# A change to a kernel

A Trainium2 kernel in raw Bass. Each change is traced through the code before it is run; then its result is given, and at the end why.

## The inputs

From the reference program:

~~~python
D_MODEL = 1024
BATCH = 1
SEQ = 1024
DEPTH = 1
GRID_W = 64
NA_HEAD_DIM = 64
NA_WIDTH = D_MODEL // 2
NA_HEADS = NA_WIDTH // NA_HEAD_DIM
NA_WIN_ROWS = 8
NA_WIN_COLS = 16
LRU_WIDTH = D_MODEL // 2
LRU_BLOCKS = 8
LRU_BLOCK_W = LRU_WIDTH // LRU_BLOCKS
LRU_C = 8.0
CONV_W = 4
FNET_WIDTH = D_MODEL // 2
FNET_GROUPS = 4
FNET_GROUP_W = FNET_WIDTH // FNET_GROUPS
N_BRANCH = 3
IN_COLS = 3 * NA_WIDTH + 2 * LRU_WIDTH + FNET_WIDTH
N_EXPERTS = 32
N_EXPERT_GROUPS = 8
EXPERTS_PER_GROUP = N_EXPERTS // N_EXPERT_GROUPS
TOP_K = 2
D_EXPERT = D_MODEL // 2
MOE_BLOCK = 128
EPS = 1e-6
kernel_name = "hybrid_na_rglru_fnet_moe_encoder"
_drawn_inputs = setup_inputs
def setup_inputs(seed: int = 0) -> dict:
    key = jax.random.key(seed)
    ks = jax.random.split(key, 32)
    L, D = DEPTH, D_MODEL
    f32 = jnp.float32
    def nrm(k, shape, fan_in, s=1.0):
        return jax.random.normal(k, shape, f32) * (s * fan_in ** -0.5)
    def small(k, shape, s=0.02):
        return jax.random.normal(k, shape, f32) * s
    u_lam = jax.random.uniform(ks[16], (L, 2, LRU_WIDTH), f32, minval=0.9, maxval=0.999)
    a_lam = u_lam ** (1.0 / LRU_C)
    lru_lambda = jnp.log(a_lam) - jnp.log1p(-a_lam)
    return {
        "x": jax.random.normal(ks[0], (BATCH, SEQ, D), f32),
        "c": jax.random.normal(ks[1], (BATCH, D), f32),
        "ada_w": nrm(ks[2], (L, D, 6 * D), D, 0.5),
        "ada_b": small(ks[3], (L, 6 * D)),
        "norm_mix_g": 1.0 + small(ks[4], (L, D), 0.05),
        "norm_ffn_g": 1.0 + small(ks[5], (L, D), 0.05),
        "w_in": nrm(ks[6], (L, D, IN_COLS), D),
        "w_branch_gate": nrm(ks[7], (L, D, N_BRANCH * D), D),
        "b_branch_gate": small(ks[8], (L, N_BRANCH * D)),
        "na_rpb": small(ks[9], (L, NA_HEADS, 2 * NA_WIN_ROWS - 1, 2 * NA_WIN_COLS - 1), 0.1),
        "lru_conv_w": nrm(ks[10], (L, CONV_W, LRU_WIDTH), CONV_W),
        "lru_conv_b": small(ks[11], (L, LRU_WIDTH)),
        "lru_w_r": nrm(ks[12], (L, 2, LRU_BLOCKS, LRU_BLOCK_W, LRU_BLOCK_W), LRU_BLOCK_W),
        "lru_b_r": small(ks[13], (L, 2, LRU_WIDTH)),
        "lru_w_i": nrm(ks[14], (L, 2, LRU_BLOCKS, LRU_BLOCK_W, LRU_BLOCK_W), LRU_BLOCK_W),
        "lru_b_i": small(ks[15], (L, 2, LRU_WIDTH)),
        "lru_lambda": lru_lambda,
        "w_proj_na": nrm(ks[17], (L, NA_WIDTH, D), NA_WIDTH),
        "w_proj_lru": nrm(ks[18], (L, LRU_WIDTH, D), LRU_WIDTH),
        "w_proj_fnet": nrm(ks[19], (L, FNET_WIDTH, D), FNET_WIDTH),
        "w_out": nrm(ks[20], (L, D, D), D),
        "w_router": nrm(ks[21], (D, N_EXPERTS), D),
        "router_bias": small(ks[22], (N_EXPERTS,), 0.01),
        "w_exp_gate": nrm(ks[23], (L, N_EXPERTS, D, D_EXPERT), D),
        "w_exp_up": nrm(ks[24], (L, N_EXPERTS, D, D_EXPERT), D),
        "w_exp_down": nrm(ks[25], (L, N_EXPERTS, D_EXPERT, D), D_EXPERT),
        "final_g": 1.0 + small(ks[26], (D,), 0.05),
    }
def setup_inputs(seed=0):
    import zlib
    import numpy as np
    out = dict(_drawn_inputs(seed))
    spreads = {}
    factors = {'b_branch_gate': 5.615, 'na_rpb': 7.632, 'lru_b_r': 29.321, 'lru_b_i': 8.0}
    for name, (base, spread) in spreads.items():
        noise = np.random.default_rng([zlib.crc32(name.encode()), seed]).standard_normal(out[name].shape)
        drawn = base * np.exp(spread * noise) if base else spread * noise
        out[name] = __import__('jax').numpy.asarray(drawn.astype(out[name].dtype))
    for name, factor in factors.items():
        out[name] = (out[name] * factor).astype(out[name].dtype)
    return out
~~~

## The kernel

This version passes the check below. Parts that the changes do not touch are left out, as marked.

~~~python
import concourse.bass as bass
from concourse import mybir
from contextlib import ExitStack
import numpy as np
D = 1024
T = 1024
P = 128
TT = T // P
KC = D // P
HALF = 512
GRID_W, ROWS = 64, 16
DH = 64
HEADS = 8
PAIRS = HEADS // 2
# ... lines 15 to 21 stand in the diff
NE, NG, EPG = 32, 8, 4
FE = 512
FC = FE // P
CAP = 32
SHIFT = 5
PAIR = 2 * CAP
# ... lines 28 to 30 left out
QT = D // 4
# ... lines 32 to 41 stand in the diff
    def mark(self, ins):
        ins.then_inc(self.sem, 1)
        self.n += 1
    def sync(self):
        self.eng.wait_ge(self.sem, self.n if self.dyn is None else self.dyn + self.n)
# ... lines 47 to 57 left out
    return EPG * group_at(i % NG) + i // NG
# ... lines 59 to 71 stand in the diff
    ctx = ExitStack()
    with ctx:
        ctx.enter_context(nc.allow_non_contiguous_dma("small parameter vectors are laid channel-major"))
        base = (nc.sbuf_base + 63) // 64 * 64
        def at(name, kb, shape, dt=f32):
            return nc.alloc_sbuf_tensor_at(name, shape, dt, offset=base + int(kb * 1024))
        def sem(name):
            return ctx.enter_context(nc.semaphore(name))
# ... lines 80 to 85 left out
        u_hi = at("u_hi", 0, [P, KC, T], f32r)
        u_lo = at("u_lo", 32, [P, KC, T], f32r)
# ... lines 88 to 107 stand in the diff
        xc = at("xc", 156, [P, T])
# ... lines 109 to 120 left out
        part = at("part", 195, [P, HALF])
# ... lines 122 to 162 left out
        before = at("before", 186, [P, P])
# ... lines 164 to 172 left out
        def small(name, shape, dt=f32):
            n = 1
            for s in shape[1:]:
                n *= s
            t = at(name, cur[0], shape, dt)
            cur[0] += (n * 4 + 31) // 32 * 32 / 1024
            assert base + cur[0] * 1024 <= nc.sbuf_usable_end, name
            return t
        ident = small("ident", [P, P])
        cvec = small("cvec", [P, KC])
        cact = small("cact", [P, KC])
        ms = small("ms", [P, TT])
        rstd = small("rstd", [P, TT])
        mod_b = small("mod_b", [P, 2, KC])
# ... lines 187 to 195 stand in the diff
        lam = small("lam", [P, 2, BC])
        lam_t = small("lam_t", [P, 4, 2, BC])
        decay = small("decay", [P, 2, BC])
# ... lines 199 to 206 left out
        quarter_f = small("quarter_f", [P, 1])
        pair_w = small("pair_w", [P, 2, TT])
        pair_s = small("pair_s", [P, 2, TT], i32)
# ... lines 210 to 216 stand in the diff
        d_y = nc.dram_tensor("d_y", (NPAIR * PAIR, D), f32, kind="Internal").ap()
# ... lines 218 to 224 left out
        mod_read, ld_mod, ada_done, acc_ps, mrow_ready, st_mod = (sem(n) for n in ("mod_read", "ld_mod", "ada_done", "acc_ps", "mrow_ready", "st_mod"))
        xt_ps, xt_full, u_hi_ready, u_lo_even, u_lo_odd = (sem(n) for n in ("xt_ps", "xt_full", "u_hi_ready", "u_lo_even", "u_lo_odd"))
# ... lines 227 to 235 stand in the diff
        xc_ready, lru_ps, lru_read, lru_free, lru_sum, lru_act, lru_rad, lru_root, lru_done = (sem(n) for n in (
            "xc_ready", "lru_ps", "lru_read", "lru_free", "lru_sum", "lru_act", "lru_rad", "lru_root", "lru_done"))
        z_ps, z_copied, z_ready, f_ps, f_sin, f_done = (sem(n) for n in ("z_ps", "z_copied", "z_ready", "f_ps", "f_sin", "f_done"))
        ld_pr, pr_split, br_tmp_ready, br_ready = (sem(n) for n in ("ld_pr", "pr_split", "br_tmp_ready", "br_ready"))
        pr_ps, gated = sem("pr_ps"), sem("gated")
# ... lines 241 to 252 left out
        ld_xg, gu_ps, y_ps, st_y = ([sem(f"e_{n}{h}") for h in range(2)] for n in ("ld_xg", "gu_ps", "y_ps", "st_y"))
        xg_ps, xT_ready, silu_ready, act_ready, ht_ps, actT_ready, y_evac = (
            sem("e_" + n) for n in ("xg_ps", "xT", "silu", "act", "ht_ps", "actT", "y_evac"))
# ... lines 256 to 271 left out
                 "d": w_exp_down[0].rearrange("e (a p) n -> e p a n", p=P)}
# ... lines 273 to 294 stand in the diff
        def hold(eng):
# ... lines 296 to 298 left out
        def _(sp):
            def load_job(k, kind, ch):
                if k >= 2:
# ... lines 302 to 308 stand in the diff
            for b in range(4):
# ... lines 310 to 315 left out
            for t in range(TT):
# ... lines 317 to 330 stand in the diff
                    for side in range(2):
                        src = w[0, d].rearrange("(c s) i j -> s i c j", s=2)[side]
                        dst = bd[64 * side:64 * side + 64, (2 * g + d) * BC:(2 * g + d + 1) * BC, 64 * side:64 * side + 64]
                        sp.dma_start(dst, src).then_inc(ld_bd, 16)
            sp.dma_start(chan[:], k_chan).then_inc(ld_chan, 16)
            sp.dma_start(t_nyq[:], k_nyq).then_inc(ld_chan, 16)
# ... lines 337 to 357 stand in the diff
                    sp.dma_start(wo[0][:], wo_v[:, :, HF[0]]).then_inc(ld_wo[0], 16)
# ... lines 359 to 426 left out
        def _(pool):
# ... lines 428 to 438 left out
            def split(k, par, need, wait_half, raw=None):
                pool.wait_ge(ld_w[par], need)
                if wait_half is not None:
                    pool.wait_ge(job_half, wait_half)
                hold(pool)
                raw = w_raw[par] if raw is None else raw
                ch(pool.tensor_copy(w_hi[par][:], raw[:]))
                pool.tensor_tensor(w_lo[par][:], raw[:], w_hi[par][:].bitcast(f32), SUB).then_inc(w_split, 1)
            pool.memset(rpb_pad[:], 0.0).then_inc(rpb_set, 1)
# ... lines 448 to 452 left out
            for n in range(1, 2 * KC, 2):
# ... lines 454 to 479 stand in the diff
                pool.wait_ge(job_evac, 2 * (GATE0 - BC + 1 + cc))
                pool.tensor_tensor(yr, lx[:, 0, cc, :], yr, MUL).then_inc(lru_done, 1)
# ... lines 482 to 537 left out
            for t in range(TT):
                if t >= YBUF:
                    pool.wait_ge(fin_ready_x, t - YBUF + 1)
                for k, y in enumerate((y0, y1)):
                    pool.indirect_dma_start(out=y[t % YBUF][:], out_offset=None, in_=d_y,
# ... lines 543 to 549 stand in the diff
                    b = 2 * v + h
                    pe.wait_ge(ld_ada[b % 3], 16 * (b // 3 + 1))
                    for i in range(KC // 2):
                        kc = h * (KC // 2) + i
                        for j in range(P // QUAD):
                            last = pe.matmul(ps[QUAD * j:QUAD * (j + 1), 2 * v, 0:2 * P], crep[:, kc, :],
# ... lines 556 to 571 left out
            def job_half_mms(k, par, h, need_split, need_evac):
                def gen():
                    if h == 0:
                        pe.wait_ge(w_split, need_split)
                    if need_evac is not None:
                        pe.wait_ge(job_evac, need_evac)
                    n = 0
                    for kc in range(KC):
                        for a, b in ((w_hi, u_hi), (w_hi, u_lo), (w_lo, u_hi)):
                            n += 1
                            ins = pe.matmul(ps[:, 5 + h, :], a[par][:, kc, :], b[:, kc, HF[h]], start=(n == 1), stop=(n == MM))
                            if n == MM:
                                ins.then_inc(job_half, 1)
                            yield
                return gen()
            def run(gen, n=10 ** 9):
                for _ in range(n):
# ... lines 589 to 597 stand in the diff
                if n < 2 * KC:
# ... lines 599 to 644 left out
            for cc in range(BC):
# ... lines 646 to 650 left out
                channel_dft(cc, 1)
# ... lines 652 to 705 stand in the diff
                        if g == 0:
                            pe.wait_ge(job_evac, 2 * (PRO + PER * hp) + 2)
                        transpose_v(g)
                run(fg)
# ... lines 710 to 801 left out
            for i in range(NE):
# ... lines 803 to 806 left out
                with pe.Fori(ends[i - 1] if i else 1, ends[i]) as p:
# ... lines 808 to 821 left out
                    for h in range(2):
                        pe.wait_ge(actT_ready, p * 2 + h)
                        pe.wait_ge(y_evac, p * 2 + h)
                        down(h, i)
# ... lines 826 to 832 stand in the diff
            def squares(t):
                sc.wait_ge(ld_x[t], 16)
                ch(sc.activation(junk[:], xn[:, t, :], ACT.Square, accum_out=ms[:, t:t + 1]))
            def roots(th):
                half = slice(4 * th, 4 * th + 4)
                sc.activation(rstd[:, half], ms[:, half], ACT.Copy).then_inc(ms_ready, 1)
# ... lines 839 to 852 left out
            sc.activation(lam_t[:, 1], lam_t[:, 0], ACT.Exp, scale=-1.0).then_inc(lam_act, 1)
            sc.wait_ge(lam_in, 2)
            sc.activation(lam_t[:, 3], lam_t[:, 2], ACT.Ln).then_inc(lam_act, 1)
# ... lines 856 to 863 stand in the diff
            flat = lambda a: a.rearrange("p a b -> p (a b)")
            def lru_factors(cc, d):
# ... lines 866 to 877 left out
                sc.activation(t_a[:], t_a[:], ACT.Tanh, scale=dec, bias=dec).then_inc(lru_act, 1)
# ... lines 879 to 881 left out
            for k in range(2):
                for h in range(2):
# ... lines 884 to 890 stand in the diff
# ... lines 891 to 893 left out
                for i, bank in enumerate((4, 7)):
                    ins = sc.activation(flat(z[:, 0, 2 * i:2 * i + 2, :]), ps[:, bank, :], ACT.Copy)
                ins.then_inc(z_copied, 1)
# ... lines 897 to 901 left out
                sc.activation(sin_part[:], ps[:, 7, :], ACT.Copy).then_inc(f_sin, 1)
                lru_roots(cc, 1)
                first_evac(k + 1, 1)
# ... lines 905 to 939 stand in the diff
            sc.wait_ge(lru_done, 4)
            sc.wait_ge(f_done, 4)
            for h in range(2):
                sc.wait_ge(st_y[h], 16)
# ... lines 944 to 1007 left out
            for t in range(TT + 1):
# ... lines 1009 to 1012 left out
                if t:
                    m = t - 1
                    sc.wait_ge(fin_ready_x, m + 1)
                    sc.activation(junk2[:], x1[:, m, :], ACT.Square, accum_out=ms2[:, m:m + 1]).then_inc(fin_ms, 1)
                    sc.wait_ge(fin_root, 2 * m + 1)
                    sc.activation(ms2[:, m:m + 1], rstd2[:, m:m + 1], ACT.Sqrt).then_inc(fin_root, 1)
# ... lines 1019 to 1025 stand in the diff
            def normalise(th):
                half = slice(4 * th, 4 * th + 4)
                dve.wait_ge(ms_ready, 2 * th + 1)
                dve.tensor_scalar(rstd[:, half], rstd[:, half], 1.0 / D, EPS, MUL, ADD).then_inc(ms_ready, 1)
# ... lines 1030 to 1080 left out
            ch.mark(dve.tensor_scalar(lru_b[:], lru_b[:], 0.5, None, MUL))
            ch(dve.tensor_scalar(decay2[:], decay[:], -8.0, None, MUL))
# ... lines 1083 to 1097 stand in the diff
                ch(dve.tensor_scalar(o[:], xr, conv_w[:, 2, cc:cc + 1], conv_b[:, cc:cc + 1], MUL, ADD))
                ch(dve.scalar_tensor_tensor(o[:, 2:], xr[:, :T - 2], conv_w[:, 0, cc:cc + 1], o[:, 2:], MUL, ADD))
                ch(dve.scalar_tensor_tensor(o[:, 1:], xr[:, :T - 1], conv_w[:, 1, cc:cc + 1], o[:, 1:], MUL, ADD))
                dve.scalar_tensor_tensor(o[:, :T - 1], xr[:, 1:], conv_w[:, 3, cc:cc + 1], o[:, :T - 1], MUL, ADD).then_inc(xc_ready, 1)
# ... lines 1102 to 1137 left out
            for cc in range(BC):
# ... lines 1139 to 1142 left out
                if cc + 1 < BC:
# ... lines 1144 to 1201 stand in the diff
            for b in range(3):
                if b:
                    dve.wait_ge(pr_ps, 2 * KC * b + PR_PRIME)
# ... lines 1205 to 1335 left out
                ch(dve.tensor_reduce(top, t3("slot"), AX.X, ALU.max))
# ... lines 1337 to 1394 left out
_INS = ["x", "c", "ada_w", "ada_b", "norm_mix_g", "norm_ffn_g", "w_in", "w_branch_gate", "b_branch_gate",
        "na_rpb", "lru_conv_w", "lru_conv_b", "lru_w_r", "lru_b_r", "lru_w_i", "lru_b_i", "lru_lambda",
# ... lines 1397 to 1405 stand in the diff
    pos = 2 * np.pi * (np.outer(t, k) % T) / T
# ... lines 1407 to 1413 stand in the diff
        "k_sin": f(np.sin(pos) / np.sqrt(T)),
        "k_nyq": f(np.broadcast_to(((-1.0) ** j)[:, None] / np.sqrt(T), (P, TT // 2))),
# ... lines 1416 to 1432 left out
~~~

## The check

Each version is built for the chip and then run in the instruction-level simulator with its race detector on. The run must end, and the outputs must be finite and agree with the reference within bounds. A version can fail by a data race, a semaphore race, a deadlock, NaN or inf, wrong values, a read of memory that it has not written, or a refusal by the build. The simulator fills memory that was never written with NaN and refuses most reads of bytes that still belong to an earlier tile. The race detector takes semaphore waits and drains, with what follows from them, as order. Queue order serves between TensorE's matmuls and transposes, except in the row-tile case below; on another engine it does not order a compute instruction's write after an earlier compute instruction's read, whatever the distance. It also counts as data races, when nothing orders them, two engines on one PSUM bank and 32-partition quadrant, reads included; two matmuls from different row tiles of one tiling mode into one bank and quadrant; and two Pool instructions in which different Q7 cores both read or both write the same 16 partitions, the cores being counted from each operand's start partition. A wait on an engine's compute instruction covers its earlier compute instructions. Most reads of SBUF or PSUM bytes last written under another tensor's name are refused, padding included.

## Change 1, to the kernel above

~~~diff
--- before.py
+++ after.py
@@ -15,7 +15,18 @@
 WIN_R, WIN_C = 8, 16
 NREL = 2 * WIN_R - 1
 RELC = 2 * WIN_C - 1
-RPAD = 128
+QR, QC = 8, 16
+KR, KW = 12, 32
+KEYS = KR * KW
+KT = KEYS // P
+CBLK = GRID_W // QC
+UNITS = ROWS // QR * CBLK
+COL0 = (0, 8, 24, 32)
+KIND = (0, 1, 1, 2)
+KINDS = 3
+SETS = ROWS // QR * KINDS
+PADR = NREL + 2 * (QR - 1) - 6
+PADC = 64
 BW = 512
 BC = BW // P
 GROUPS = 4
@@ -32,10 +43,7 @@
 EPS = 1e-6
 NEG = -1e30
 YBUF = 4
-PRIME = 2
 QUAD = 32
-def done(n):
-    return n + 1 + PRIME
 class Chain:
     def __init__(self, eng, sem):
         self.eng, self.sem, self.n, self.dyn = eng, sem, 0, None
@@ -59,13 +67,19 @@
 def matrix_at(i, w):
     m = 3 * i + "gud".index(w)
     return m % RING, 16 * (m // RING + 1)
-def band(r):
-    return min(max(r - WIN_R // 2, 0), ROWS - WIN_R)
+def place(u):
+    hp, r = divmod(u, UNITS)
+    return (hp,) + divmod(r, CBLK)
+def bias_set(u):
+    hp, half, c = place(u)
+    return (hp * 2 + half) * KINDS + KIND[c]
+def last_unit(n):
+    return n // KINDS * CBLK + (0, 2, 3)[n % KINDS]
 def build(nc, x, c, ada_w, ada_b, norm_mix_g, norm_ffn_g, w_in, w_branch_gate, b_branch_gate,
           na_rpb, lru_conv_w, lru_conv_b, lru_w_r, lru_b_r, lru_w_i, lru_b_i, lru_lambda,
           w_proj_na, w_proj_lru, w_proj_fnet, w_out, w_router, router_bias,
           w_exp_gate, w_exp_up, w_exp_down, final_g,
-          k_ident, k_window, k_before, k_chan, k_cos, k_sin, k_nyq, out):
+          k_ident, k_colmask, k_rowmask, k_before, k_chan, k_cos, k_sin, k_nyq, out):
     f32, f32r, i32, bf16 = mybir.dt.float32, mybir.dt.float32r, mybir.dt.int32, mybir.dt.bfloat16
     ALU, ACT, AX = mybir.AluOpType, mybir.ActivationFunctionType, mybir.AxisListType
     ADD, SUB, MUL = ALU.add, ALU.subtract, ALU.mult
@@ -88,20 +102,19 @@
         u_full = [at(f"u_full{i}", kb, [P, HALF]) for i, kb in enumerate((64, 66, 76, 78))]
         y_na = at("y_na", 64, [P, BC, T])
         lx = at("lx", 80, [P, 3, BC, T])
-        qT = at("qT", 128, [P, 2, T])
+        qT = at("qT", 128, [P, 2, 2, CBLK, P])
         kT = at("kT", 136, [P, 2, T])
-        vT = at("vT", 144, [P, T])
-        vtok = at("vtok", 148, [P, 2, 15, P])
-        bias = at("bias", 163, [P, 2, NREL * GRID_W])
-        window = at("window", 170.5, [P, GRID_W])
+        vT = at("vT", 100, [P, CBLK, ROWS, KW])
+        prob = at("prob", 144, [P, 2, 2, KEYS])
+        probT = at("probT", 150, [P, 2, KT, P])
+        vtok = at("vtok", 153, [P, 2, 4 * CBLK, P])
+        bias = at("bias", 195, [P, 3, 2, KEYS])
         w_raw = [at(f"w_raw{i}", 171 + 4 * i, [P, KC, P]) for i in range(2)]
         w_hi = [at(f"w_hi{i}", 179 + 4 * i, [P, KC, P], f32r) for i in range(2)]
         w_lo = [at(f"w_lo{i}", 187 + 4 * i, [P, KC, P], f32r) for i in range(2)]
-        prob = [at(f"prob{i}", 195 + 2 * i, [P, HALF]) for i in range(2)]
-        probT = [at(f"probT{i}", 199 + 2 * i, [P, 4, P]) for i in range(2)]
-        q_bd = [at(f"q_bd{i}", 203 + 0.5 * i, [P, P]) for i in range(2)]
-        o_bd = [at(f"o_bd{i}", 204 + 0.5 * i, [P, P]) for i in range(2)]
-        rpb_pad = at("rpb_pad", 195, [HEADS * NREL, RPAD])
+        rpb_pad = at("rpb_pad", 204, [4 * PADR, 2, PADC])
+        table = at("table", 100, [4 * PADR, KINDS * QC, KW])
+        colmask = at("colmask", 106, [4 * PADR, KINDS * QC, KW])
         t_cos = at("t_cos", 128, [P, TT // 2, HALF])
         t_sin = at("t_sin", 136, [P, TT // 2, HALF])
         bd = at("bd", 148, [P, 16, P])
@@ -187,9 +200,10 @@
         norm_g = small("norm_g", [P, KC])
         modv = small("modv", [P, 2, KC])
         u_scale = small("u_scale", [P, KC])
-        nmax = small("nmax", [P, 2])
-        rsum = small("rsum", [P, 2])
-        rinv = small("rinv", [P, 2])
+        nmax = small("nmax", [P, 2, 2])
+        rsum = small("rsum", [P, 2, 2])
+        rinv = small("rinv", [P, 2, 2])
+        rowmask = small("rowmask", [P, 2, 2 * KR])
         conv_w = small("conv_w", [P, 4, BC])
         conv_b = small("conv_b", [P, BC])
         lru_b = small("lru_b", [P, 4, BC])
@@ -210,7 +224,7 @@
         starts = small("starts", [1, NE + 1], i32)
         zero_i = small("zero_i", [CAP, LIST], i32)
         ps = ctx.enter_context(nc.psum_tensor("ps", [P, 8, HALF], f32))
-        d_rpb = nc.dram_tensor("d_rpb", (HEADS * NREL, RPAD), f32, kind="Internal")
+        d_table = nc.dram_tensor("d_table", (HEADS, KINDS, QC, PADR, KW), f32, kind="Internal")
         d_mod = nc.dram_tensor("d_mod", (4, D), f32, kind="Internal").ap()
         d_u2 = nc.dram_tensor("d_u2", (T, D), f32, kind="Internal").ap()
         d_list = nc.dram_tensor("d_list", (CAP * LIST, 1), i32, kind="Internal").ap()
@@ -227,9 +241,10 @@
         ld_w = [sem(f"ld_w{i}") for i in range(2)]
         w_split, job_half, job_evac = sem("w_split"), sem("job_half"), sem("job_evac")
         vt_ps, vt_evac = sem("vt_ps"), sem("vt_evac")
-        q_staged, s_ps, s_biased, p_ready, pt_ps, pt_ready, o_ps, o_ready, ot_ps, y_ready = (sem("at_" + n) for n in (
-            "q_staged", "s_ps", "s_biased", "p_ready", "pt_ps", "pt_ready", "o_ps", "o_ready", "ot_ps", "y_ready"))
-        rpb_set, rpb_in, rpb_out, bias_ready = (sem(n) for n in ("rpb_set", "rpb_in", "rpb_out", "bias_ready"))
+        s_ps, s_biased, p_exp, p_ready, pt_ps, pt_ready, o_ps, y_ready = (sem("at_" + n) for n in (
+            "s_ps", "s_biased", "p_exp", "p_ready", "pt_ps", "pt_ready", "o_ps", "y_ready"))
+        rpb_set, rpb_in, ld_mask, table_set, st_table, bias_ready = (sem(n) for n in (
+            "rpb_set", "rpb_in", "ld_mask", "table_set", "st_table", "bias_ready"))
         ld_bias = sem("ld_bias")
         bd_zero, ld_bd, ld_chan, ld_dft = sem("bd_zero"), sem("ld_bd"), sem("ld_chan"), sem("ld_dft")
         lam_act, lam_in, decay_ready = (sem(n) for n in ("lam_act", "lam_in", "decay_ready"))
@@ -273,22 +288,25 @@
         u2_rows = d_u2.rearrange("t (q n) -> (t q) n", q=4)
         u2_d = d_u2.rearrange("(t p) d -> p t d", p=P)
         Q, K, V, XR, YR, FR = range(6)
-        FIRST_JOBS = [(XR, 0), (FR, 0), (XR, 1), (FR, 1), (XR, 2), (FR, 2), (XR, 3), (FR, 3), (V, 0), (YR, 0), (Q, 0), (K, 0)]
-        FILL = [[(kind, hp + 1) for kind in (V, Q, K)] for hp in range(PAIRS - 1)] + [[(YR, ch) for ch in range(1, BC)]]
+        FIRST_JOBS = [(XR, 0), (FR, 0), (XR, 1), (FR, 1), (XR, 2), (FR, 2), (XR, 3), (FR, 3), (V, 0), (YR, 0), (K, 0), (Q, 0)]
+        FILL = [[(kind, hp + 1) for kind in (V, K, Q)] for hp in range(PAIRS - 1)] + [[(YR, ch) for ch in range(1, BC)]]
         PRO, PER = len(FIRST_JOBS), len(FILL[0])
         GATE0 = PRO + PER * PAIRS
         BRANCH = [0, 2 * D, D]
-        VT0 = 6
+        VT0 = 3
         XBANK = [4, 7, 0, 1]
         MM = 24
         HF = [slice(0, HALF), slice(HALF, T)]
-        BACK = [slice(63, None, -1), slice(127, 63, -1)]
-        def finish_unit(n_jobs, i, h):
-            return (MM * (2 * i + h + 1) - 1) // (n_jobs * 2 * MM // ROWS)
+        SHARE = 2 * MM * PER // UNITS
+        SBANK, TBANK, YBANK = (0, 2), (3, 4), 7
+        def finish_at(i, h):
+            u, n = divmod(MM * (2 * i + h + 1) - 1, SHARE)
+            return u, n // (SHARE // 2)
         GATED_PRIME = 4
         GATED_ALL = 6 * KC + GATED_PRIME
         PR_PRIME = 4
-        ATT_ALL = done(PAIRS * ROWS - 1)
+        ATT_ALL = PAIRS * UNITS
+        cells = lambda a: a.rearrange("p (r c) -> p r c", c=GRID_W)
         def half_of(a, half):
             n = a.shape[1] // 2
             return a[:, half * n:(half + 1) * n, :]
@@ -302,7 +320,7 @@
                     sp.wait_ge(w_split, k - 1)
                 cols = slice(kind * BW + ch * P, kind * BW + (ch + 1) * P)
                 sp.dma_start(w_raw[k % 2][:], w_in_v[:, :, cols]).then_inc(ld_w[k % 2], 16)
-            for dst, src in ((cvec[:], c[0].rearrange("(p c) -> p c", c=KC)), (ident[:], k_ident), (window[:], k_window),
+            for dst, src in ((cvec[:], c[0].rearrange("(p c) -> p c", c=KC)), (ident[:], k_ident), (rowmask[:], k_rowmask),
                              (mod_b[:], ada_b[0, :2 * D].rearrange("(v p c) -> p v c", v=2, c=KC)),
                              (norm_g[:], chan_major(norm_mix_g[0]))):
                 sp.dma_start(dst, src).then_inc(ld_const, 16)
@@ -317,14 +335,22 @@
                 sp.dma_start(xn[:, t, :], x_v[:, t, :]).then_inc(ld_x[t], 16)
             load_job(2, *FIRST_JOBS[2])
             sp.wait_ge(rpb_set, 1)
-            sp.dma_start(rpb_pad[:, 48:48 + RELC], na_rpb[0].rearrange("h r c -> (h r) c")).then_inc(rpb_in, 16)
-            sp.wait_ge(rpb_in, 16)
-            sp.dma_start(d_rpb.ap(), rpb_pad[:]).then_inc(rpb_out, 16)
-            def load_bias(hp):
+            for head in range(HEADS):
+                p0 = head % 4 * PADR + 4
+                sp.dma_start(rpb_pad[p0:p0 + NREL, head // 4, QC:QC + RELC], na_rpb[0, head]).then_inc(rpb_in, 16)
+            def store_table(g):
+                sp.wait_ge(table_set, g + 1)
+                for i in range(4):
+                    dst = d_table.ap()[4 * g + i].rearrange("k i r c -> r (k i) c")
+                    sp.dma_start(dst, table[i * PADR:(i + 1) * PADR]).then_inc(st_table, 16)
+            def load_bias(n):
+                if n >= 3:
+                    sp.wait_ge(s_biased, 2 * (last_unit(n - 3) + 1))
+                hp, half, kind = n // SETS, n // KINDS % 2, n % KINDS
                 for side in range(2):
-                    src = bass.AP(d_rpb, ((2 * hp + side) * NREL) * RPAD, [[1, GRID_W], [RPAD, NREL], [1, GRID_W]])
-                    dst = bias[64 * side:64 * side + 64, hp % 2, :].rearrange("p (r c) -> p r c", r=NREL)
-                    sp.dma_start(dst, src).then_inc(ld_bias, 16)
+                    first = (((2 * hp + side) * KINDS + kind) * QC * PADR + 4 * (1 - half)) * KW
+                    src = bass.AP(d_table, first, [[KW, QR], [PADR * KW, QC], [1, KEYS]])
+                    sp.dma_start(bias[:, n % 3, side, :], src).then_inc(ld_bias, 16)
             sp.wait_ge(bd_zero, 1)
             for g, w in enumerate((lru_w_r, lru_w_i)):
                 for d in range(2):
@@ -337,21 +363,37 @@
             sp.wait_ge(ada_used, 4)
             sp.dma_start(t_cos[:], k_cos.rearrange("(t p) n -> p t n", p=P)).then_inc(ld_dft, 16)
             sp.dma_start(t_sin[:], k_sin.rearrange("(t p) n -> p t n", p=P)).then_inc(ld_dft, 16)
-            sp.wait_ge(rpb_out, 16)
-            load_bias(0)
-            for k in range(3, PRO):
+            load_job(3, *FIRST_JOBS[3])
+            sp.wait_ge(xt_ps, 2 * KC)
+            sp.dma_start(colmask[:].rearrange("p a b -> p (a b)"), k_colmask.partition_broadcast(4 * PADR)).then_inc(ld_mask, 16)
+            for k in range(4, PRO):
                 load_job(k, *FIRST_JOBS[k])
+                if k < 6:
+                    store_table(k - 4)
+            jobs = [job for pair_jobs in FILL for job in pair_jobs]
+            load_job(PRO, *jobs[0])
+            load_job(PRO + 1, *jobs[1])
+            sp.wait_ge(f_done, 4)
+            for h in range(2):
+                sp.wait_ge(st_y[h], 16)
+            sp.wait_ge(st_table, 16 * HEADS)
+            for n in range(3):
+                load_bias(n)
+            load_job(PRO + 2, *jobs[2])
             for hp in range(PAIRS):
-                for i, job in enumerate(FILL[hp]):
-                    load_job(PRO + PER * hp + i, *job)
-                if hp == PAIRS - 1:
-                    break
-                sp.wait_ge(bias_ready, hp + 1)
-                if hp:
-                    sp.wait_ge(s_biased, done(ROWS * hp - 1))
-                else:
-                    sp.wait_ge(f_done, 4)
-                load_bias(hp + 1)
+                n, i = SETS * hp, PER * (hp + 1)
+                more = hp < PAIRS - 1
+                load_bias(n + 3)
+                if more:
+                    load_job(PRO + i, *jobs[i])
+                load_bias(n + 4)
+                load_bias(n + 5)
+                if more:
+                    load_job(PRO + i + 1, *jobs[i + 1])
+                    load_bias(n + 6)
+                    load_bias(n + 7)
+                    load_job(PRO + i + 2, *jobs[i + 2])
+                    load_bias(n + 8)
             for b in range(3):
                 if b == 2:
                     sp.wait_ge(pr_ps, 2 * KC + PR_PRIME)
@@ -454,26 +496,55 @@
                 kc, th = n % KC, n // KC
                 pool.wait_ge(u_hi_ready, n + 1)
                 pool.tensor_tensor(u_lo[:, kc, HF[th]], u_full[n % 4][:], u_hi[:, kc, HF[th]].bitcast(f32), SUB).then_inc(u_lo_odd, 1)
-            def mask_bias(sl, need):
-                pool.wait_ge(ld_bias, need)
-                b3 = bias[:, sl, :].rearrange("p (r c) -> p r c", c=GRID_W)
-                win = window[:].unsqueeze(1).to_broadcast([P, NREL, GRID_W])
-                pool.tensor_tensor(b3, b3, win, ADD).then_inc(bias_ready, 1)
+            def build_table(g):
+                if g:
+                    pool.wait_ge(st_table, 16 * 4)
+                for kind in range(KINDS):
+                    v = rpb_pad[:, g, QC - 8 * kind:QC - 8 * kind + KW]
+                    shifted = bass.AP(v.tensor, v.offset, [v.ap[0], [1, QC], [1, KW]])
+                    own = slice(kind * QC, (kind + 1) * QC)
+                    ins = pool.tensor_tensor(table[:, own, :], shifted, colmask[:, own, :], ADD)
+                    if kind == KINDS - 1:
+                        ins.then_inc(table_set, 1)
+                    else:
+                        ch.mark(ins)
+            def mask_bias(n):
+                pool.wait_ge(ld_bias, 32 * (n + 1))
+                b3 = bias[:, n % 3].rearrange("p h (r c) -> p (h r) c", c=KW)
+                rows = rowmask[:, n // KINDS % 2, :].unsqueeze(2).to_broadcast([P, 2 * KR, KW])
+                pool.tensor_tensor(b3, b3, rows, ADD).then_inc(bias_ready, 1)
             pool.wait_ge(ld_const, 16 * 5)
             split(2, 0, 32, 2)
-            mask_bias(0, 32)
+            pool.wait_ge(rpb_in, 16 * HEADS)
+            pool.wait_ge(ld_mask, 16)
+            build_table(0)
             pool.wait_ge(zero_set, 1)
             spare = (NPAIR - NE) // 2 * PAIR
             for h in range(2):
                 rows = d_y[NE * PAIR + spare * h:NE * PAIR + spare * (h + 1), :].rearrange("(p k) (a n) -> p (k a) n", p=P, n=2 * P)
                 pool.dma_start(rows, zero_row[:].unsqueeze(1).to_broadcast([P, spare * D // P // (2 * P), 2 * P])).then_inc(st_y[h], 16)
-            for k in range(3, PRO):
+            def split_job(k):
                 split(k, k % 2, 16 * (k // 2 + 1), 2 * k - 2)
+            split_job(3)
+            build_table(1)
+            for k in range(4, PRO):
+                split_job(k)
+            for n in range(3):
+                mask_bias(n)
+            split_job(PRO)
+            split_job(PRO + 1)
             for hp in range(PAIRS):
-                for k in range(PRO + PER * hp, PRO + PER * (hp + 1)):
-                    split(k, k % 2, 16 * (k // 2 + 1), 2 * k - 2)
+                n, k = SETS * hp, PRO + PER * hp
+                mask_bias(n + 3)
+                mask_bias(n + 4)
+                split_job(k + 2)
+                mask_bias(n + 5)
                 if hp < PAIRS - 1:
-                    mask_bias((hp + 1) % 2, hp * 32 + 64)
+                    mask_bias(n + 6)
+                    split_job(k + 3)
+                    mask_bias(n + 7)
+                    mask_bias(n + 8)
+                    split_job(k + 4)
             pool.wait_ge(lru_sum, BC)
             for cc in range(BC - 1):
                 yr = lx[:, 1, cc, :]
@@ -543,7 +614,7 @@
                                             in_offset=bass.IndirectOffsetOnAxis(ap=pair_s[:, k, t:t + 1], axis=0)).then_inc(ld_y[t % YBUF], 16)
         @block.tensor
         def _(pe):
-            for s_, n_ in ((s_ps, PRIME), (pt_ps, PRIME), (o_ps, PRIME), (ot_ps, PRIME), (pr_ps, PR_PRIME), (acc_ps, 1), (gu_ps[1], 1), (y_ps[1], 1), (xg_ps, 1), (ht_ps, 1)):
+            for s_, n_ in ((pr_ps, PR_PRIME), (acc_ps, 1), (gu_ps[1], 1), (y_ps[1], 1), (xg_ps, 1), (ht_ps, 1)):
                 pe.sem_inc(s_, n_)
             def mod_vector(v):
                 for h in range(2):
@@ -589,9 +660,9 @@
                     if next(gen, "end") == "end":
                         return
             def transpose_v(g):
-                for i in range(4 * g, min(4 * g + 4, 15)):
-                    t0 = i * P if i < 8 else (i - 8) * P + GRID_W
-                    last = pe.transpose(ps[:, 1, (i % 4) * P:(i % 4 + 1) * P], vT[:, t0:t0 + P], ident[:])
+                for c in range(CBLK):
+                    src = vT[:, c, 4 * g:4 * g + 4, :].rearrange("p r k -> p (r k)")
+                    last = pe.transpose(ps[:, 1, c * P:(c + 1) * P], src, ident[:])
                 last.then_inc(vt_ps, 1)
             first_job = [job_half_mms(0, 0, h, 1, None) for h in range(2)]
             for n in range(2 * KC + 6):
@@ -652,54 +723,59 @@
                 half_job(2 * cc + 3, 0)
                 position_dft(cc)
                 half_job(2 * cc + 3, 1)
+            def scores(u):
+                hp, half, c = place(u)
+                if c == 0:
+                    pe.wait_ge(job_evac, 2 * (PRO + PER * hp) - 1 + half)
+                pe.wait_ge(s_biased, 2 * u)
+                for h in range(2):
+                    own = slice(DH * h, DH * (h + 1))
+                    keys = cells(kT[own, hp % 2])[:, 4 * half:4 * half + KR, COL0[c]:COL0[c] + KW]
+                    pe.matmul(ps[:, SBANK[h], 0:KEYS], qT[own, hp % 2, half, c, :], keys, start=True, stop=True).then_inc(s_ps, 1)
             pe.wait_ge(lru_read, 2 * BC)
-            for g in range(4):
+            for g in range(3):
                 half_job(2 * BC + 2 + g // 2, g % 2)
                 if g:
                     pe.wait_ge(vt_evac, g)
+                else:
+                    pe.wait_ge(f_done, 4)
                 transpose_v(g)
-            def scores(hp_k, r, u):
-                pe.wait_ge(q_staged, done(u))
-                pe.wait_ge(s_biased, done(u - 1))
-                rs = band(r) * GRID_W
-                rhs = kT[:, hp_k, rs:rs + HALF]
-                pe.matmul(ps[:, 0, :], q_bd[r % 2][:], rhs, start=True, stop=True).then_inc(s_ps, 1)
-            pe.wait_ge(job_evac, 2 * PRO)
-            scores(0, 0, 0)
-            pe.wait_ge(f_done, 4)
+            last_job = job_half_mms(PRO - 1, (PRO - 1) % 2, 1, PRO, 2 * (PRO - 1))
+            run(last_job, MM // 4)
+            pe.wait_ge(vt_evac, 3)
+            transpose_v(3)
+            scores(0)
+            run(last_job)
             def pair(hp):
-                par = hp % 2
-                nxt = (hp + 1) % 2
                 more = hp < PAIRS - 1
-                share = 2 * MM * PER // ROWS
                 def fill():
                     for k in range(PRO + PER * hp, PRO + PER * (hp + 1)):
                         for h in range(2):
                             yield from job_half_mms(k, k % 2, h, k + 1, 2 * k + h - 1)
                 fg = fill()
-                for r in range(ROWS):
-                    u = hp * ROWS + r
-                    if r < ROWS - 1:
-                        scores(par, r + 1, u + 1)
-                    elif more:
-                        scores(nxt, 0, u + 1)
-                    pe.wait_ge(p_ready, done(u))
-                    pe.wait_ge(pt_ready, done(u - 2))
-                    for i in range(4):
-                        last = pe.transpose(ps[:, 2 + 5 * (r % 2), i * P:(i + 1) * P], prob[r % 2][:, i * P:(i + 1) * P], ident[:])
-                    last.then_inc(pt_ps, 1)
-                    run(fg, share // 2)
-                    pe.wait_ge(pt_ready, done(u))
-                    pe.wait_ge(o_ready, done(u - 1))
-                    t0 = band(r) // 2 if band(r) % 2 == 0 else 8 + band(r) // 2
-                    for i in range(4):
-                        rhs = vtok[:, par, t0 + i, :]
-                        last = pe.matmul(ps[:, 3, 0:P], probT[r % 2][:, i, :], rhs, start=(i == 0), stop=(i == 3))
+                for r in range(UNITS):
+                    u = hp * UNITS + r
+                    _, half, c = place(u)
+                    if u + 1 < PAIRS * UNITS:
+                        scores(u + 1)
+                    pe.wait_ge(pt_ready, 2 * u)
+                    for h in range(2):
+                        pe.wait_ge(p_ready, 2 * u + h + 1)
+                        for i in range(KT):
+                            last = pe.transpose(ps[:, TBANK[h], i * P:(i + 1) * P], prob[:, u % 2, h, i * P:(i + 1) * P], ident[:])
+                        last.then_inc(pt_ps, 1)
+                    run(fg, SHARE // 2)
+                    pe.wait_ge(pt_ready, 2 * u + 2)
+                    if u >= 2:
+                        pe.wait_ge(y_ready, u - 1)
+                    cols = slice(u % 2 * P, (u % 2 + 1) * P)
+                    for i in range(KT):
+                        for h in range(2):
+                            own = slice(DH * h, DH * (h + 1))
+                            last = pe.matmul(ps[own, YBANK, cols], vtok[:, hp % 2, (half + i) * CBLK + c, own], probT[:, h, i, :],
+                                             start=(i == 0), stop=(i == KT - 1))
                     last.then_inc(o_ps, 1)
-                    run(fg, share - share // 2)
-                    pe.wait_ge(o_ready, done(u))
-                    pe.wait_ge(y_ready, done(u - 1))
-                    pe.transpose(ps[:, 4, 0:P], o_bd[r % 2][:], ident[:]).then_inc(ot_ps, 1)
+                    run(fg, SHARE - SHARE // 2)
                     if more and VT0 <= r < VT0 + 4:
                         g = r - VT0
                         pe.wait_ge(vt_evac, hp * 4 + 4 + g)
@@ -826,7 +902,7 @@
         @block.scalar
         def _(sc):
             ch = Chain(sc, ch_act)
-            for s_, n_ in ((p_ready, PRIME), (pt_ready, PRIME), (y_ready, PRIME), (silu_ready, 1), (y_evac, 3), (mrow_ready, 1), (st_mod, 16)):
+            for s_, n_ in ((silu_ready, 1), (y_evac, 3), (mrow_ready, 1), (st_mod, 16)):
                 sc.sem_inc(s_, n_)
             sc.wait_ge(ld_const, 16 * 5)
             sc.activation(cact[:], cvec[:], ACT.Silu).then_inc(cact_ready, 1)
@@ -856,8 +932,22 @@
             def evac(k, h, kind, ch, slot):
                 sc.wait_ge(job_half, 2 * k + (h + 1))
                 hold(sc)
-                dst = (qT[:, slot, HF[h]], kT[:, slot, HF[h]], vT[:, HF[h]])[kind] if kind < XR else lx[:, kind - XR, ch, HF[h]]
-                sc.activation(dst, ps[:, 5 + h, :], ACT.Gelu_apprx_tanh if kind == YR else ACT.Copy,
+                src = ps[:, 5 + h, :]
+                if kind == Q:
+                    dst = qT[:, slot, h].rearrange("p c (r i) -> p r c i", i=QC)
+                    src = src.rearrange("p (r c i) -> p r c i", c=CBLK, i=QC)[:, ::-1, :, ::-1]
+                elif kind == K:
+                    dst = kT[:, slot, HF[h]]
+                elif kind == V:
+                    if k < PRO:
+                        sc.wait_ge(st_table, 16 * HEADS)
+                    rows = slice(QR * h, QR * (h + 1))
+                    inner = bass.AP(src.tensor, src.offset + COL0[1], [src.ap[0], [COL0[2] - COL0[1], 2], [GRID_W, QR], [1, KW]])
+                    sc.activation(vT[:, 1:3, rows, :], inner, ACT.Copy)
+                    dst, src = vT[:, ::3, rows, :], src.rearrange("p (r c k) -> p c r k", c=2, k=KW)
+                else:
+                    dst = lx[:, kind - XR, ch, HF[h]]
+                sc.activation(dst, src, ACT.Gelu_apprx_tanh if kind == YR else ACT.Copy,
                               scale=DH ** -0.5 if kind == Q else 1.0).then_inc(job_evac, 1)
             def first_evac(k, h):
                 evac(k, h, *FIRST_JOBS[k], 0)
@@ -884,7 +974,6 @@
                     first_evac(k, h)
             sc.wait_ge(u_lo_even, KC)
             sc.wait_ge(u_lo_odd, KC)
-            sc.wait_ge(rpb_out, 16)
             sc.wait_ge(decay_ready, 1)
             for cc in range(BC):
                 k = 2 * cc + 2
@@ -905,35 +994,35 @@
             for k in range(2 * BC + 2, PRO):
                 for h in range(2):
                     first_evac(k, h)
-            def exps(r, u):
-                sc.wait_ge(s_biased, done(u))
-                sc.wait_ge(o_ready, done(u - 2))
-                sc.activation(prob[r % 2][:], prob[r % 2][:], ACT.Exp, bias=nmax[:, r % 2:r % 2 + 1],
-                              accum_out=rsum[:, r % 2:r % 2 + 1]).then_inc(p_ready, 1)
-            exps(0, 0)
+            def exps(u):
+                for h in range(2):
+                    sc.wait_ge(s_biased, 2 * u + h + 1)
+                    p = prob[:, u % 2, h, :]
+                    sc.activation(p, p, ACT.Exp, bias=nmax[:, u % 2, h:h + 1], accum_out=rsum[:, u % 2, h:h + 1]).then_inc(p_exp, 1)
+            exps(0)
             def pair(hp):
-                nxt = (hp + 1) % 2
-                for r in range(ROWS):
-                    u = hp * ROWS + r
-                    sc.wait_ge(pt_ps, done(u))
-                    sc.wait_ge(o_ps, done(u - 2))
-                    sc.activation(probT[r % 2][:].rearrange("p a b -> p (a b)"), ps[:, 2 + 5 * (r % 2), :], ACT.Copy).then_inc(pt_ready, 1)
-                    if r < ROWS - 1:
-                        exps(r + 1, u + 1)
-                    elif hp < PAIRS - 1:
-                        exps(0, u + 1)
-                    for i in range(PER):
-                        for h in range(2):
-                            if finish_unit(PER, i, h) == r:
-                                evac(PRO + PER * hp + i, h, *FILL[hp][i], nxt)
-                    sc.wait_ge(ot_ps, done(u))
+                for r in range(UNITS):
+                    u = hp * UNITS + r
+                    _, half, c = place(u)
+                    if u:
+                        sc.wait_ge(o_ps, u)
+                    for h in range(2):
+                        sc.wait_ge(pt_ps, 2 * u + h + 1)
+                        sc.activation(probT[:, h].rearrange("p a b -> p (a b)"), ps[:, TBANK[h], 0:KEYS], ACT.Copy).then_inc(pt_ready, 1)
+                    if u + 1 < PAIRS * UNITS:
+                        exps(u + 1)
+                    def finished(part):
+                        for i in range(PER):
+                            for h in range(2):
+                                if finish_at(i, h) == (r, part):
+                                    evac(PRO + PER * hp + i, h, *FILL[hp][i], (hp + 1) % 2)
+                    finished(0)
+                    sc.wait_ge(o_ps, u + 1)
                     hold(sc)
-                    for side in range(2):
-                        sl = slice(64 * side, 64 * side + 64)
-                        dst = y_na[sl, hp, r * GRID_W:(r + 1) * GRID_W]
-                        ins = sc.activation(dst, ps[sl, 4, BACK[side]], ACT.Copy)
-                        if side:
-                            ins.then_inc(y_ready, 1)
+                    src = ps[:, YBANK, u % 2 * P:(u % 2 + 1) * P].rearrange("p (r i) -> p r i", i=QC)[:, ::-1, ::-1]
+                    dst = cells(y_na[:, hp])[:, QR * half:QR * (half + 1), QC * c:QC * (c + 1)]
+                    sc.activation(dst, src, ACT.Copy).then_inc(y_ready, 1)
+                    finished(1)
             for hp in range(PAIRS):
                 pair(hp)
             sc.wait_ge(w_split, GATE0)
@@ -1019,7 +1108,7 @@
         @block.vector
         def _(dve):
             ch = Chain(dve, ch_dve)
-            for s_, n_ in ((s_biased, PRIME), (o_ready, PRIME), (gated, GATED_PRIME), (q_staged, PRIME), (ada_done, 1), (xT_ready, 1), (act_ready, 1), (actT_ready, 1)):
+            for s_, n_ in ((gated, GATED_PRIME), (ada_done, 1), (xT_ready, 1), (act_ready, 1), (actT_ready, 1)):
                 dve.sem_inc(s_, n_)
             dve.wait_ge(cact_ready, 1)
             dve.tensor_copy(crep[:], cact[:].unsqueeze(2).to_broadcast([P, KC, QUAD])).then_inc(crep_ready, 1)
@@ -1083,15 +1172,8 @@
             ch.mark(dve.memset(ones_f[:], 1.0))
             dve.tensor_scalar(decay[:], decay[:], -4.0, None, MUL).then_inc(decay_ready, 1)
             def v_tiles(g, par):
-                n = min(4, 15 - 4 * g)
-                dst = vtok[:, par, 4 * g:4 * g + n, :]
-                dve.tensor_copy(dst, ps[:, 1, 0:n * P].rearrange("p (a b) -> p a b", b=P)).then_inc(vt_evac, 1)
-            def stage_q(r, par):
-                for side in range(2):
-                    sl = slice(64 * side, 64 * side + 64)
-                    ins = dve.tensor_copy(q_bd[r % 2][sl, BACK[side]], qT[sl, par, r * GRID_W:(r + 1) * GRID_W])
-                    if side:
-                        ins.then_inc(q_staged, 1)
+                dst = vtok[:, par, CBLK * g:CBLK * (g + 1), :]
+                dve.tensor_copy(dst, ps[:, 1, :].rearrange("p (a b) -> p a b", b=P)).then_inc(vt_evac, 1)
             def conv(cc):
                 xr, o = lx[:, 0, cc, :], xc
                 dve.wait_ge(job_evac, 4 * cc + 2)
@@ -1144,58 +1226,35 @@
                     conv(cc + 1)
                 spectrum(cc)
                 lru_scan(cc, 1)
-            for h in range(2):
-                dve.wait_ge(st_y[h], 16)
-            ch.mark(dve.memset(q_bd[0][:], 0.0))
-            ch.mark(dve.memset(q_bd[1][:], 0.0))
-            ch.mark(dve.memset(o_bd[0][:], 0.0))
-            ch.mark(dve.memset(o_bd[1][:], 0.0))
+            dve.wait_ge(f_done, 4)
             for g in range(4):
                 dve.wait_ge(vt_ps, g + 1)
                 v_tiles(g, 0)
-            ch.sync()
-            dve.wait_ge(job_evac, 2 * (FIRST_JOBS.index((Q, 0)) + 1))
-            stage_q(0, 0)
-            stage_q(1, 0)
-            dve.wait_ge(bias_ready, 1)
-            def biased(r, u, par):
-                dve.wait_ge(s_ps, done(u))
-                dve.wait_ge(pt_ps, done(u - 2))
-                d0 = (band(r) - r + WIN_R - 1) * GRID_W
-                ch(dve.tensor_tensor(prob[r % 2][:], ps[:, 0, :], bias[:, par, d0:d0 + HALF], ADD))
-                dve.tensor_reduce(nmax[:, r % 2:r % 2 + 1], prob[r % 2][:], AX.X, ALU.max, negate=True).then_inc(s_biased, 1)
-            biased(0, 0, 0)
-            def pair(hp):
-                par = hp % 2
-                nxt = (hp + 1) % 2
-                for r in range(ROWS):
-                    u = hp * ROWS + r
-                    if r < ROWS - 1:
-                        biased(r + 1, u + 1, par)
-                    elif hp < PAIRS - 1:
-                        dve.wait_ge(bias_ready, hp + 2)
-                        biased(0, u + 1, nxt)
-                    if r < ROWS - 2:
-                        stage_q(r + 2, par)
-                    elif hp < PAIRS - 1:
-                        if r == ROWS - 2:
-                            dve.wait_ge(job_evac, 2 * (PRO + PER * hp) + 4)
-                        stage_q(r + 2 - ROWS, nxt)
-                    dve.wait_ge(o_ps, done(u))
-                    dve.wait_ge(p_ready, done(u))
-                    ch(dve.reciprocal(rinv[:, r % 2:r % 2 + 1], rsum[:, r % 2:r % 2 + 1]))
-                    dve.wait_ge(ot_ps, done(u - 2))
-                    for side in range(2):
-                        sl = slice(64 * side, 64 * side + 64)
-                        ins = dve.tensor_scalar(o_bd[r % 2][sl, sl], ps[sl, 3, sl], rinv[sl, r % 2:r % 2 + 1], None, MUL)
-                        if side:
-                            ins.then_inc(o_ready, 1)
+            def softmax(u):
+                dve.wait_ge(bias_ready, bias_set(u) + 1)
+                if u >= 2:
+                    dve.wait_ge(pt_ps, 2 * (u - 1))
+                sl = u % 2
+                for h in range(2):
+                    dve.wait_ge(s_ps, 2 * u + h + 1)
+                    ch.mark(dve.tensor_tensor(prob[:, sl, h, :], ps[:, SBANK[h], 0:KEYS], bias[:, bias_set(u) % 3, h, :], ADD))
+                ch.sync()
+                for h in range(2):
+                    dve.tensor_reduce(nmax[:, sl, h:h + 1], prob[:, sl, h, :], AX.X, ALU.max, negate=True).then_inc(s_biased, 1)
+                for h in range(2):
+                    dve.wait_ge(p_exp, 2 * u + h + 1)
+                    ch(dve.reciprocal(rinv[:, sl, h:h + 1], rsum[:, sl, h:h + 1]))
+                    dve.tensor_scalar(prob[:, sl, h, :], prob[:, sl, h, :], rinv[:, sl, h:h + 1], None, MUL).then_inc(p_ready, 1)
+            softmax(0)
+            for hp in range(PAIRS):
+                for r in range(UNITS):
+                    u = hp * UNITS + r
+                    if u + 1 < PAIRS * UNITS:
+                        softmax(u + 1)
                     if hp < PAIRS - 1 and VT0 <= r < VT0 + 4:
                         g = r - VT0
                         dve.wait_ge(vt_ps, hp * 4 + (g + 5))
-                        v_tiles(g, nxt)
-            for hp in range(PAIRS):
-                pair(hp)
+                        v_tiles(g, (hp + 1) % 2)
             yr = lx[:, 1, BC - 1, :]
             dve.wait_ge(job_evac, 2 * GATE0)
             dve.tensor_tensor(yr, lx[:, 0, BC - 1, :], yr, MUL).then_inc(lru_done, 1)
@@ -1397,9 +1456,12 @@
         "w_proj_na", "w_proj_lru", "w_proj_fnet", "w_out", "w_router", "router_bias",
         "w_exp_gate", "w_exp_up", "w_exp_down", "final_g"]
 def constants():
-    w, cc = np.arange(GRID_W)[:, None], np.arange(GRID_W)[None, :]
-    start = np.clip(w - WIN_C // 2, 0, GRID_W - WIN_C)
-    window = np.where((cc >= start) & (cc < start + WIN_C), 0.0, NEG)
+    i, key = QC - 1 - np.arange(QC)[:, None], np.arange(KW)[None, :]
+    first = [np.maximum(i - WIN_C // 2, 0), i, np.minimum(i + WIN_C // 2, KW - WIN_C)]
+    colmask = np.stack([np.where((key >= f0) & (key < f0 + WIN_C), 0.0, NEG) for f0 in first])
+    r, row = QR - 1 - np.arange(P)[:, None] // QC, np.arange(KR)[None, :]
+    first = [np.maximum(r - WIN_R // 2, 0), np.minimum(r, WIN_R // 2)]
+    rowmask = np.stack([np.tile(np.where((row >= f0) & (row < f0 + WIN_R), 0.0, NEG), (1, 2)) for f0 in first], 1)
     j = np.arange(P)
     chan = 2 * np.pi * (np.outer(j, j) % P) / P
     t, k = np.arange(T // 2), np.concatenate([np.arange(0, HALF, 2), np.arange(1, HALF, 2)])
@@ -1407,7 +1469,8 @@
     f = lambda a: np.ascontiguousarray(a, dtype=np.float32)
     return {
         "k_ident": f(np.eye(P)),
-        "k_window": f(np.concatenate([window[::-1], window[::-1]])),
+        "k_colmask": f(colmask.reshape(-1)),
+        "k_rowmask": f(rowmask),
         "k_before": f(np.triu(np.ones((P, P)), 1)),
         "k_chan": f(np.concatenate([np.cos(chan), np.sin(chan)], 1) / np.sqrt(P)),
         "k_cos": f(np.cos(pos) / np.sqrt(T)),
~~~

### Trace

1. The diff, in order.
   - Constants: attention goes from 16 single-row units per pair to 8 units (`UNITS`) of 8x16 queries by 384 keys. PADR = 15+14-6 = 23, SETS = 6. `PRIME` and `done` go.
   - SBUF: `qT`, `vT` (100), `prob` (144), `probT` (150), `vtok` (153), `bias` (195, three slots), `rpb_pad` (204), `table` (100), `colmask` (106). Smalls change, and `rowmask` is new.
   - DRAM `d_table` replaces `d_rpb`; new semaphores `ld_mask`, `table_set`, `st_table`, `p_exp`.
   - SP: rpb loads, table stores, and `load_bias(n)` for 24 sets. Pool: `build_table`, `mask_bias(n)`.
   - PE: `transpose_v`, row-tiled scores in banks 0/2, transposes in banks 3/4, output in bank 7. ScalarE: `evac`, `exps`, y copy. DVE: `softmax`. Constants are rebuilt.

2. SBUF extents. `bias` is 3·2·384·4 = 9216 B, 195 to 204. `rpb_pad` is 512 B, 204 to 204.5, inside the old `o_bd` range. `prob` 6144 B is 144 to 150, `probT` 3072 B is 150 to 153, `vtok` 16 KiB is 153 to 169, below `w_raw` at 171. `table` and `colmask` are 6144 B each, 100 to 112. `vT` is 8 KiB, 100 to 108. `rowmask` adds 192 B per partition to the smalls; their start is left out, so that total cannot be formed.

3. Does `table`/`colmask`/`vT` collide with `lx` (80 to 128)? YR chunk 0 is 96 to 100, and chunks 1 to 3 are 100 to 112, first written in the last pair's `FILL`. The first V evac waits `sc.wait_ge(st_table, 16 * HEADS)`, so all table stores are done. The last `transpose_v` is in pair 2, ahead of pair 3's YR matmuls in PE order, and the evac waits `job_half`. Closed.

4. Table contents. A head's 15 rows go to p0 = 23·(head%4)+4 and columns 16 to 46. For kind 0, query column 15-i and key k give relative index k+i, which is pad column 16+k+i; the largest is 62, below 64. Kinds 1 and 2 shift by 8 and 16, matching COL0 8 against query 16 and 32 against 48. Rows: partition rr·16+i reads from rr+4(1-half), 12 rows, largest 7+11+4 = 22, below 23. `rpb_pad` is memset first and `rpb_in` waits for all 128. The indices are right.

5. Table handshakes. `store_table(0)` waits `table_set` 1, and `build_table(1)` waits `st_table` 64, which is exactly the first four stores; the next four need `table_set` 2. `load_job(5)` needs `w_split` 4, given by `split_job(3)`, which stands before `build_table(1)`. No cycle, and no other increment can meet the 64.

6. The bias stream. The writer is `sp.dma_start(bias[:, n % 3, side, :], src).then_inc(ld_bias, 16)`, two per set. The reader is `pool.wait_ge(ld_bias, 32 * (n + 1))`. SP does `for n in range(3): load_bias(n)`, and `if n >= 3` skips the only wait inside. So six DMAs, worth 96, go out with nothing between them, all on `ld_bias`.
   Question: does 32 mean that set 0 has landed? By the Trainium skill's DMA page a DMA's increment of 16 is made of separate completions of its engines, completion is not FIFO per issuing engine, and when DMAs in flight share one semaphore a wait for an intermediate multiple can pass on the later DMA's early completions. For example, 12 from set 0 side 0, 12 from side 1 and 8 from set 1 make 32 with part of slot 0 not landed. Pool then runs `pool.tensor_tensor(b3, b3, rows, ADD)` in place on slot 0.

7. Does another wait close that? Before `mask_bias(0)` Pool has `split_job(k)` up to 11, which waits `ld_w[par]`, a different semaphore whose DMAs say nothing of the bias ones. The loads wait `f_done`, `st_y` and `st_table`, all before the first bias DMA. Nothing separates set 0's increments from set 1's.
   In the replaced version SP waited `bias_ready, hp + 1` before the next `load_bias`, so one set at a time was in flight and 32 counted all of it. That wait left with the block.
   The steady state has the same shape: `load_bias(4)` waits `s_biased` 6 (unit 2, set 1), while set 3 may still be outstanding as far as that wait shows. The other streams keep apart: `ld_w` by parity, `ld_x[t]`, `ld_ada[b % 3]`. This stays open: the waits for 32 and 64 can be met by different increments.

8. Is the `load_bias` DMA legal? The source is [8,16,384] and the destination [128,384], equal counts and equal order. The partition stays the destination's dim 0. Whether the builder wants equal ranks is not printed, so nothing is rested on it.

9. Slot reuse. Set n+3 waits `s_biased` 2·(last_unit(n)+1). For n = 0, 1, 2 the last units are 0, 2, 3, so 2, 6, 8. DVE's reduces follow its reads of `bias`, behind `ch.sync()`. Closed.

10. Scores. K = 64 at partitions 0 and 64 gives two row tiles, but they write different banks, 0 and 2. `scores(u)` waits `s_biased` 2u, so unit u-1's PSUM reads are over. `job_evac` 23 and 24 for pair 0 match Q as job 11. For banks 3 and 4, unit u's transposes wait `pt_ready` 2u. `prob` slot reuse waits `pt_ps` 2(u-1), the transposes of u-2. Closed.

11. Bank 7: does the matmul of unit u meet ScalarE's read of unit u-1? The printed wait `y_ready, u - 1` covers only u-2. But PE also waits `pt_ready` 2u+2, and ScalarE issues those copies after the y copy of u-1, so that wait covers it. The two heads write 64-partition column tiles, different quadrants, so each `start` clears only its own. Closed.

12. Fill and deadlock. SHARE = 18. Job 14 starts at matmul 96, in unit 5; its split follows `mask_bias(4)`, which needs softmax of unit 2. Job 13 starts in unit 2, and its split precedes the pair loop. Job 15 starts in unit 8; its split follows `mask_bias(6)`, which needs unit 4. `load_job(17)` needs `w_split` 16, which is split 15. No cycle.

13. V and Q evacuation. Each operand has three free dims, PSUM is read as fp32, and `vT[:, 1:3]` with `vT[:, ::3]` fills all four blocks. The first copy carries no increment, but the second follows it on ScalarE. Closed.

14. Weighing. Attention arithmetic, banks and slots hold. The fault that stands is `ld_bias`: six DMAs in flight on one semaphore with waits at 32 and 64. It needs no special schedule to be present, since no order lies between the increments, and it is met at `mask_bias(0)`. The unordered access to `bias` is its consequence. The forecast is a semaphore race. Remaining doubt lies in the rank of that DMA and in how strictly same-queue increments are judged.

Verdict before the run: it fails with a semaphore race (chance of passing: 13 in 100).

### Result

The version failed with a semaphore race.

~~~text
SemaphoreRace: Pool (I-1214) waits for semaphore $155 ld_bias >= 32, which can be met by SP (I-307) (incremented it to 16), SP (I-308) (incremented it to 32) and also by SP (I-311) (incremented it to 80), SP (I-312) (incremented it to 96): on hardware the wait may pass after either.
~~~

## Trying a fix

Steps 6 and 7 found it. I-307 and I-308 bring `ld_bias` to 16 and 32, and I-311 and I-312 to 80 and 96; Pool's I-1214 asks for 32. Each of the three `bias` slots needs its own count, which keeps three sets in flight.

~~~diff
--- before.py
+++ after.py
@@ -246,5 +246,5 @@
         rpb_set, rpb_in, ld_mask, table_set, st_table, bias_ready = (sem(n) for n in (
             "rpb_set", "rpb_in", "ld_mask", "table_set", "st_table", "bias_ready"))
-        ld_bias = sem("ld_bias")
+        ld_bias = [sem(f"ld_bias{i}") for i in range(3)]
         bd_zero, ld_bd, ld_chan, ld_dft = sem("bd_zero"), sem("ld_bd"), sem("ld_chan"), sem("ld_dft")
         lam_act, lam_in, decay_ready = (sem(n) for n in ("lam_act", "lam_in", "decay_ready"))
@@ -351,5 +351,5 @@
                     first = (((2 * hp + side) * KINDS + kind) * QC * PADR + 4 * (1 - half)) * KW
                     src = bass.AP(d_table, first, [[KW, QR], [PADR * KW, QC], [1, KEYS]])
-                    sp.dma_start(bias[:, n % 3, side, :], src).then_inc(ld_bias, 16)
+                    sp.dma_start(bias[:, n % 3, side, :], src).then_inc(ld_bias[n % 3], 16)
             sp.wait_ge(bd_zero, 1)
             for g, w in enumerate((lru_w_r, lru_w_i)):
@@ -510,5 +510,5 @@
                         ch.mark(ins)
             def mask_bias(n):
-                pool.wait_ge(ld_bias, 32 * (n + 1))
+                pool.wait_ge(ld_bias[n % 3], 32 * (n // 3 + 1))
                 b3 = bias[:, n % 3].rearrange("p h (r c) -> p (h r) c", c=KW)
                 rows = rowmask[:, n // KINDS % 2, :].unsqueeze(2).to_broadcast([P, 2 * KR, KW])
~~~

Each slot's wait counts both DMAs of its set. Set n+3 is issued only after `s_biased`, which follows `bias_ready` of set n and so Pool's wait on that slot; its increments are therefore ordered after that wait. The eighth use of a slot reaches 256. Two more semaphores are taken from a total that is not printed in full. The larger risk is a second fault in the new attention code or in left-out lines, hidden until now. Chance of passing: 77 in 100.

The patched version passed the check.

The run confirms the repair in the simulator; the patched version was not run on a chip. The patch cures the fault: each awaited value is the full count of the loads issued so far on its slot's semaphore, and set n+3 follows Pool's wait for set n. It gives up no overlap and no part of the change, only two more semaphores. No second fault showed, and no other printed stream needs the same repair.

## Why change 1 failed

The deciding rule is in the message and on the Trainium skill's DMA page: DMA completion is not FIFO per issuing engine, so with several in flight on one semaphore an intermediate value does not say whose bytes landed.

Before the change SP's `sp.wait_ge(bias_ready, hp + 1)` kept one set in flight on the same semaphore. By that page a chip could be harmed (not run): `mask_bias` could add the row mask to stale bytes, and the late DMA would overwrite the sum.

The trace in hindsight. The verdict before the run was right, and steps 6 and 7 decided it. Step 6's example borrows from set 1, while the message names the increments to 80 and 96, which are the fifth and sixth and so those of set 2; the mechanism is the same. The later-set case in step 7 and the wait for 64 are not named by the message. Step 2 left the smalls total open and step 8 the shape of the `load_bias` DMA; the patched version keeps both, so this check accepts them. Step 14's doubt, whether increments from one queue are judged apart, is settled by the message.

To carry over. When a change lets several DMAs be in flight on one semaphore where a removed wait had allowed one set at a time, check that every increment a wait does not count is ordered after that wait, or after the increments that it counts. A semaphore for each buffer slot serves where the slot's next load is ordered in that way.
